# A change to a kernel

A Trainium2 kernel in raw Bass. Each change is traced through the code before it is run; then its result is given, and at the end why.

## The inputs

From the reference program:

~~~python
D_MODEL = 1024
BATCH = 1
SEQ = 256
DEPTH = 2
DEC_BATCH = 1
DEC_SEQ = 32
PAST_LEN = 128
CHUNK = 64
EPS = 1e-6
ROPE_THETA = 10000.0
NEG = -1e30
A_HEADS = 8
A_KV_HEADS = 2
A_GROUP = A_HEADS // A_KV_HEADS
A_HEAD_DIM = 64
WINDOW = 128
WIN_CHUNKS = WINDOW // CHUNK
A_SCALE = A_HEAD_DIM ** -0.5
B_HEADS = 8
B_NOPE = 64
B_ROPE = 32
B_V = 64
B_QK = B_NOPE + B_ROPE
Q_LORA = 256
KV_LORA = 128
B_SCALE = B_QK ** -0.5
Q_BLOCK = 128
MIX_WIDTH = A_HEADS * A_HEAD_DIM + B_HEADS * B_V
S0 = A_HEADS * A_HEAD_DIM
S1 = S0 + A_KV_HEADS * A_HEAD_DIM
S2 = S1 + A_KV_HEADS * A_HEAD_DIM
S3 = S2 + Q_LORA
S4 = S3 + KV_LORA
IN_WIDTH = S4 + B_ROPE
D_FF = 2816
N_EXPERTS = 8
TOP_K = 2
N_DENSE = (DEPTH + 1) // 2
N_MOE = DEPTH // 2
kernel_name = 'hybrid_swa_sink_mla_streaming_step'
~~~

The reference program's inputs, by name, type and shape:

~~~text
x_prompt: float32 [1, 256, 1024]
x_sample: float32 [1, 32, 1024]
cache_swa_k: float32 [2, 1, 128, 2, 64]
cache_swa_v: float32 [2, 1, 128, 2, 64]
cache_mla_ckv: float32 [2, 1, 128, 128]
cache_mla_krope: float32 [2, 1, 128, 32]
ln_attn: float32 [2, 1024]
w_in: float32 [2, 1024, 1184]
a_q_norm: float32 [2, 64]
a_k_norm: float32 [2, 64]
a_sinks: float32 [2, 8]
b_cq_norm: float32 [2, 256]
b_w_uq: float32 [2, 256, 768]
b_ckv_norm: float32 [2, 128]
b_w_ukv: float32 [2, 128, 1024]
b_qn_norm: float32 [2, 64]
b_qr_norm: float32 [2, 32]
b_kn_norm: float32 [2, 64]
b_kr_norm: float32 [2, 32]
w_o: float32 [2, 1024, 1024]
ln_ffn: float32 [2, 1024]
ffn_w_gate: float32 [1, 1024, 2816]
ffn_w_up: float32 [1, 1024, 2816]
ffn_w_down: float32 [1, 2816, 1024]
moe_router: float32 [1, 1024, 8]
moe_w_gate: float32 [1, 8, 1024, 2816]
moe_w_up: float32 [1, 8, 1024, 2816]
moe_w_down: float32 [1, 8, 2816, 1024]
~~~

## The kernel

This version passes the check below. Parts that the changes do not touch are left out, as marked.

~~~python
from contextlib import ExitStack
import concourse.bass as bass
from concourse import mybir
F32 = mybir.dt.float32
F32R = mybir.dt.float32r
I32 = mybir.dt.int32
U32 = mybir.dt.uint32
ALU = mybir.AluOpType
ACT = mybir.ActivationFunctionType
AX_X = mybir.AxisListType.X
P = 128
D = 1024
KD = D // P
SEQ, DEC = 256, 32
TOK = SEQ + DEC
ROWS = [P, P, DEC]
TOFF = [0, P, 2 * P]
CHUNK, WINDOW = 64, 128
HEADS, KVH, HD = 8, 2, 64
GRP = HEADS // KVH
NOPE, ROPE, VD, QK = 64, 32, 64, 96
# ... lines 22 to 26 left out
FT = DFF // P
NE = 8
DEPTH = 2
EPS = 1e-6
A_SCALE, B_SCALE = HD ** -0.5, QK ** -0.5
KEYS = 4
KOFF = [0, 128, 256, 384]
NKEY = 416
KROWS = [P, P, P, DEC]
KT_OF_TILE = [0, 1, 3]
KEYS_OF = [(0, 1), (0, 2), (2, 4)]
# ... lines 38 to 46 stand in the diff
DENSE_PAIRS, MOE_PAIRS = 3, 4
SLOT_W = 2048
ABSENT = 1000.0
CONST = {}
# ... lines 51 to 57 left out
GAIN = {}
# ... lines 59 to 63 left out
GAIN_W = _at
ITEMS = [("k", 2), ("k", 0), ("q", 0), ("k", 1), ("q", 1), ("q", 2), ("k", 3)]
# ... lines 66 to 75 left out
def weight_plan():
# ... lines 77 to 83 left out
            plan += DENSE
            plan += [None] * (-len(plan) % RING)
# ... lines 86 to 115 stand in the diff
    for l in range(DEPTH):
        jobs += [("h", l, t) for t in range(3)]
        jobs += [(kind, l, *n) for kind, *n in FRONT]
# ... lines 119 to 141 left out
def build(nc, a, out, consts):
# ... lines 143 to 145 left out
    for n, key in enumerate(plan):
# ... lines 147 to 152 left out
    before = {}
    for n, key in enumerate(plan):
# ... lines 155 to 159 left out
    for n, key in enumerate(plan):
        if key is not None and key not in DENSE:
            tally[n % RING] += 1
            used_at[key] = tally[n % RING]
    EXPERT = expert_plan()
    unit = {key: u for u, key in enumerate(EXPERT)}
# ... lines 166 to 169 left out
    with ExitStack() as ctx:
        def sb(name, shape, dt=F32):
            return ctx.enter_context(nc.sbuf_tensor(name, shape, dt))
        def sem(name):
            return ctx.enter_context(nc.semaphore(name))
        ring = sb("ring", [P, RING, SLOT_W])
        cst = sb("cst", [P, CONST_W])
        gains = sb("gains", [P, DEPTH, GAIN_W])
        ln_rows = sb("ln_rows", [4 * KD, P])
# ... lines 179 to 185 stand in the diff
        wr = sb("wr", [P, KD, NE])
        yT = sb("yT", [P, 2, 2, TOK])
# ... lines 188 to 193 left out
        slab_w = (nc.sbuf_usable_end - slab_at) // 4 - 32
        sb("slab", [P, slab_w])
        def at(name, offset, shape, dt=F32):
            n = 1
            for s in shape[1:]:
                n *= s
            assert offset + n <= slab_w, (name, offset + n, slab_w)
            return nc.alloc_sbuf_tensor_at(name, shape, dt, offset=slab_at + 4 * offset)
        XN, HT = 0, 3 * D
        PHASE = HT + KD * TOK
        xn = at("xn", XN, [P, 3, D])
        hT = at("hT", HT, [P, KD, TOK])
        w_hi = [at(f"w_hi{i}", PHASE + 2 * SLOT_W * i, [P, SLOT_W], F32R) for i in range(MOE_PAIRS)]
        w_lo = [at(f"w_lo{i}", PHASE + 2 * SLOT_W * i + SLOT_W, [P, SLOT_W], F32R) for i in range(MOE_PAIRS)]
# ... lines 208 to 216 left out
        carve = Carve(PHASE)
# ... lines 218 to 240 left out
        qkb = carve("qkb", 2, HEADS * QK)
        vb = carve("vb", KEYS, HEADS * VD)
# ... lines 243 to 248 stand in the diff
        hT_lo = at("hT_lo", HT, [P, KD, TOK], F32R)
        sg = yT
# ... lines 251 to 280 stand in the diff
        loaded_c = sem("loaded_c")
        loaded_ln = sem("loaded_ln")
        loaded_g = [sem(f"loaded_g{l}") for l in range(DEPTH)]
# ... lines 284 to 294 left out
        xn_ready = sem("xn_ready")
# ... lines 296 to 309 left out
        stored = sem("stored")
        hi_ready = sem("hi_ready")
        lo_ready = sem("lo_ready")
        pair_used = sem("pair_used")
        tok_hi = sem("tok_hi")
        tok_ready = sem("tok_ready")
# ... lines 316 to 340 stand in the diff
        def G(name, l, rows=P):
            at, w = GAIN[name]
            return gains[0:rows, l, at:at + w]
        def pair(key, rows=P):
            p = jobs[key] % 4
            return ps[0:rows, 2 * p:2 * p + 2, :].rearrange("p a b -> p (a b)")
# ... lines 347 to 352 stand in the diff
            eng.wait_ge(bank_free[jobs[key] % 4], jobs[key] // 4 + 1)
        def wait_room(eng, key):
# ... lines 355 to 360 left out
        def norm_no(l, w, t):
            return 3 * (2 * l + w) + t + 1
        def bc(v, n):
            return v.unsqueeze(2).to_broadcast([v.shape[0], v.shape[1], n])
        def bh(v, n):
            return v.unsqueeze(1).to_broadcast([v.shape[0], n, v.shape[1]])
        ND = len(DENSE)
        unit_job = {}
        down_used = {}
        for n, key in enumerate(DENSE):
            if key[0] != "down":
                unit_job[n] = key
            elif key[2] == 5:
# ... lines 374 to 380 stand in the diff
            m = n - DENSE_PAIRS
            if m >= 0:
                if m in unit_job:
                    wait_full(eng, unit_job[m])
                else:
                    eng.wait_ge(pair_used, down_used[m])
        def dense_size(key):
# ... lines 388 to 394 stand in the diff
        @block.sync
        def _(sp):
            for t in range(2):
                sp.dma_start(xres[:, t, :], a["x_prompt"][0, t * P:(t + 1) * P, :]).then_inc(loaded_x, 16)
            sp.dma_start(xres[0:DEC, 2, :], a["x_sample"][0]).then_inc(loaded_x, 16)
            sp.dma_start(cst[:, :], consts).then_inc(loaded_c, 16)
            def source(key):
                kind = key[0]
# ... lines 403 to 425 left out
            for key in plan:
# ... lines 427 to 434 left out
                src, n, w = source(key)
                sp.dma_start(slot(key, n, w), src).then_inc(w_ready[slot_of[key]], 16)
                if key[0] == "uq":
                    if key[1]:
                        wait_full(sp, ("tz", KD - 1))
                    sp.dma_start(w_ukv, a["b_w_ukv"][key[1]]).then_inc(ukv_ready, 16)
            def load_unit(u, e):
# ... lines 442 to 452 stand in the diff
                slot_room(last_in_slot[u])
                load_unit(u, 0)
            def load_expert(j, e):
                after = sp.snap((e + 1) % NE)
                for u in range(RING, len(EXPERT) + RING):
                    sp.wait_ge(lo_ready, j * len(EXPERT) + (ND + u - RING + 1))
# ... lines 459 to 461 left out
            sp.wait_ge(plan_ready, 1)
            rounds = sp.value_load(nround[0:1, 0:1], min_val=1, max_val=ROUNDS)
            with sp.If(rounds > 1):
# ... lines 465 to 470 stand in the diff
            for l in range(DEPTH):
                pool.dma_start(kc[:, l, :], a["cache_swa_k"][l, 0].rearrange("s h d -> s (h d)")).then_inc(loaded_cache, 16)
# ... lines 473 to 478 stand in the diff
                if l == 1:
                    wait_out(pool, ("to", 0, 2))
                for name, (rc, rsn, w) in rot.items():
# ... lines 482 to 487 left out
                    pool.tensor_tensor(rsn[:, :, hw:w], ss[:, :, hw:w], bh(g[:, 0:hw], 2), ALU.mult).then_inc(rot_ready, 1)
                pool.wait_ge(rows_ready, 3 * l + 3)
                for t in range(3):
                    rows = ROWS[t]
# ... lines 492 to 495 left out
                    pool.dma_start(o_c, ckv[0:rows, t, :]).then_inc(stored, 16)
                    pool.dma_start(o_r, kr[0:rows, t, :]).then_inc(stored, 16)
                for t, o_k, o_v in ((1, out["k_p"], out["v_p"]), (2, out["k_s"], out["v_s"])):
# ... lines 499 to 512 stand in the diff
        def _(act):
            A = nc.scalar.activation
            act.dma_start(ln_rows[0:2 * KD, :], a["ln_attn"].rearrange("l (k p) -> (l k) p", p=P)).then_inc(loaded_ln, 16)
            act.dma_start(ln_rows[2 * KD:4 * KD, :], a["ln_ffn"].rearrange("l (k p) -> (l k) p", p=P)).then_inc(loaded_ln, 16)
            act.wait_ge(warm_set, 1)
            def split_hi(src, n, hi, size):
                A(hi[:, 0:size], src[:, 0:size], ACT.Copy).then_inc(hi_ready, 1)
# ... lines 520 to 524 left out
            def moe_hi_part(j, u, first=False):
                s = u % RING
                if first:
# ... lines 528 to 537 stand in the diff
                for t in range(3):
# ... lines 539 to 546 left out
                    A(xn[0:r, t, :], xres[0:r, t, :], ACT.Square, accum_out=ssx[0:r, t:t + 1]).then_inc(sumsq_x, 1)
                    act.wait_ge(sumsq_x, norm_no(l, w, t))
                    A(rtx[0:r, t:t + 1], ssx[0:r, t:t + 1], ACT.Sqrt, bias=C("eps", r), scale=1.0 / D).then_inc(root_x, 1)
            for l in range(DEPTH):
# ... lines 551 to 661 left out
                if l == 0:
# ... lines 663 to 682 left out
                    for n in range(DENSE_PAIRS, ND):
# ... lines 684 to 687 left out
                        if n == DENSE.index(("down", 0, 5)) + DENSE_PAIRS:
# ... lines 689 to 733 stand in the diff
            V = nc.vector
            steps = [0]
            V.memset(warm[:, :], 0.0).then_inc(warm_set, 1)
            def link(ins):
                steps[0] += 1
                ins.then_inc(dve_step, 1)
                dve.wait_ge(dve_step, steps[0])
            dve.wait_ge(ln_done, 1)
            V.tensor_copy(ln_cols[:, :], ps[:, 0, 0:4 * KD]).then_inc(ln_evac, 1)
# ... lines 743 to 749 left out
            def moe_lo_part(j, u, first=False):
                q = u % MOE_PAIRS
                done = ND + u + 1 if first else j * len(EXPERT) + (ND + u + 1)
# ... lines 753 to 783 left out
            for l in range(DEPTH):
# ... lines 785 to 854 left out
                for g in range(STEPS):
# ... lines 856 to 889 left out
                    if g >= 2:
# ... lines 891 to 894 left out
                        c0 = (typ == "b") * 512 + hg * 256
# ... lines 896 to 899 left out
                def add_rows(key, d):
# ... lines 901 to 903 left out
                    free(V.tensor_tensor(xres[0:DEC, 2, d * P:(d + 1) * P], xres[0:DEC, 2, d * P:(d + 1) * P],
                                         v[0:DEC, 2, :], ALU.add), key)
                for d in range(KD):
# ... lines 907 to 917 stand in the diff
                    elif d in SPLIT_AT:
                        moe_lo_part(0, SPLIT_AT.index(d), first=True)
                norm(l, 1)
                if l == 0:
                    for t in range(3):
                        c0, c1 = TOFF[t], TOFF[t] + ROWS[t]
                        dve.wait_ge(tok_hi, t + 1)
                        V.tensor_tensor(hT_lo[:, :, c0:c1], hT[:, :, c0:c1], hT_hi[:, :, c0:c1].bitcast(F32), ALU.subtract)\
                            .then_inc(tok_ready, 1)
# ... lines 927 to 933 left out
                        free(V.tensor_tensor(aa[:, b, :, :], sg[:, b, :, :], u, ALU.mult), ("up", i))
                    def act_low(i):
                        dve.wait_ge(dense_hi, i + 1)
                        V.tensor_tensor(aT_lo[:, 2 * i:2 * i + 2, :], aa[:, i % 2, :, :], aT_hi[:, 2 * i:2 * i + 2, :].bitcast(F32),
                                        ALU.subtract).then_inc(dense_act, 1)
                    for n in range(DENSE_PAIRS, ND):
# ... lines 940 to 943 left out
                        if n == DENSE.index(("down", 0, 5)) + DENSE_PAIRS:
                            for d in range(4):
                                add_rows(("tz", d), d)
# ... lines 947 to 956 stand in the diff
            lp = pair(("router",))
            V.tensor_copy(lg[:, 0:2, :], lp[:, 0:2 * NE].rearrange("p (t e) -> p t e", e=NE))
            free(V.tensor_copy(lg[0:DEC, 2, :], lp[0:DEC, 2 * NE:3 * NE]), ("router",))
# ... lines 960 to 994 left out
            link(V.tensor_scalar(cnt[0:1, 10:11], cnt[0:1, 8:9], 2 * SLOTS + 0.5, 1.0, ALU.is_gt, ALU.add))
            V.tensor_tensor(nround[:, :], cnt[0:1, 9:10], cnt[0:1, 10:11], ALU.add).then_inc(plan_ready, 1)
# ... lines 997 to 1065 stand in the diff
            tr = nc.tensor.transpose
            seen = set()
# ... lines 1068 to 1075 left out
            ident = C("ident")
# ... lines 1077 to 1323 left out
                          start=(u == 0), stop=(u == 2))
            full(ins, key)
# ... lines 1326 to 1432 stand in the diff
        "moe_w_up", "moe_w_down"]
_OUTS = [("y_p", (1, SEQ, D)), ("y_s", (1, DEC, D)), ("k_p", (DEPTH, 1, WINDOW, KVH, HD)), ("v_p", (DEPTH, 1, WINDOW, KVH, HD)),
         ("ckv_p", (DEPTH, 1, SEQ, KL)), ("kr_p", (DEPTH, 1, SEQ, ROPE)), ("k_s", (DEPTH, 1, DEC, KVH, HD)),
         ("v_s", (DEPTH, 1, DEC, KVH, HD)), ("ckv_s", (DEPTH, 1, DEC, KL)), ("kr_s", (DEPTH, 1, DEC, ROPE))]
def shape_constants():
    import numpy as np
    out = np.zeros((P, CONST_W), np.float32)
    def put(name, v):
        at, w = CONST[name]
        out[:, at:at + w] = v
# ... lines 1443 to 1447 left out
    for w, c_name, s_name in ((HD, "c64", "s64"), (ROPE, "c32", "s32")):
        half = w // 2
        inv = np.float32(10000.0) ** (-(np.arange(half, dtype=np.float32) / np.float32(half)))
        for tile in range(2):
            ang = (row + P * tile).astype(np.float32)[:, None] * inv[None, :]
            c, s = np.cos(ang), np.sin(ang)
            at = CONST[c_name][0] + tile * w
# ... lines 1455 to 1483 left out
~~~

## The check

Each version is built for the chip and then run in the instruction-level simulator with its race detector on. The run must end, and the outputs must be finite and agree with the reference within bounds. A version can fail by a data race, a semaphore race, a deadlock, NaN or inf, wrong values, a read of memory that it has not written, or a refusal by the build. The simulator fills memory that was never written with NaN and refuses most reads of bytes that still belong to an earlier tile. The race detector takes semaphore waits and drains, with what follows from them, as order. Queue order serves between TensorE's matmuls and transposes, except in the row-tile case below; on another engine it does not order a compute instruction's write after an earlier compute instruction's read, whatever the distance. It also counts as data races, when nothing orders them, two engines on one PSUM bank and 32-partition quadrant, reads included; two matmuls from different row tiles of one tiling mode into one bank and quadrant; and two Pool instructions in which different Q7 cores both read or both write the same 16 partitions, the cores being counted from each operand's start partition. A wait on an engine's compute instruction covers its earlier compute instructions. Most reads of SBUF or PSUM bytes last written under another tensor's name are refused, padding included.

## Change 1, to the kernel above

~~~diff
--- before.py
+++ after.py
@@ -38,9 +38,11 @@
 SLOTS = P
 ROUNDS = (TOK + SLOTS - 1) // SLOTS
 NJ = NE * ROUNDS
-CW = 512
+CW = 1024
 CHUNKS = (DFF + CW - 1) // CW
 WIDTH = [min(CW, DFF - CW * c) for c in range(CHUNKS)]
+KUNIT = [[2, 2, 2, 2], [2, 2, 2, 2], [2, 2, 1, 1]]
+SPARE = TOK + P
 DW = 2 * P
 DCH = DFF // DW
 RING = 6
@@ -86,30 +88,27 @@
     return plan
 def expert_plan():
     order = []
-    for c in range(CHUNKS + 2):
+    for c in range(CHUNKS + 1):
+        if c == 2:
+            order += [("down", 0, h) for h in range(4)]
         if c < CHUNKS:
-            order += [(m, c, h) for m in ("gate", "up") for h in range(2)]
-        if c >= 2:
-            order += [("down", c - 2, h) for h in range(2)]
-    return order
+            order += [(m, c, h) for m in ("gate", "up") for h in range(4)]
+    return order + [("down", c, h) for c in (1, 2) for h in range(4)]
 def moe_events():
     at = {key: u for u, key in enumerate(expert_plan())}
     ev = {}
-    def put(u, what, c=0):
-        ev.setdefault(u, []).append((what, c))
-    put(at["up", 0, 1] + MOE_PAIRS, "act", 0)
-    put(at["gate", 0, 1] + MOE_PAIRS, "scatter", 0)
-    put(at["gate", 0, 1] + MOE_PAIRS, "scatter", 1)
-    put(at["up", 0, 1] + MOE_PAIRS + 1, "scatter", 2)
-    for c in range(1, CHUNKS):
-        put(at["up", c, 1] + MOE_PAIRS, "act", c)
-        if c == 1:
-            put(at["up", 1, 1] + MOE_PAIRS, "slots")
-        put((at["up", 1, 1] if c == 1 else at["down", c - 2, 1]) + MOE_PAIRS, "turned", c - 1)
-    put(at["up", 2, 1] + MOE_PAIRS + 2, "picks")
-    put(at["down", CHUNKS - 3, 1] + MOE_PAIRS + 1, "tokens")
-    put(at["down", CHUNKS - 3, 1] + MOE_PAIRS + 1, "turned", CHUNKS - 1)
-    put(at["down", CHUNKS - 1, 1] + MOE_PAIRS, "output")
+    def put(key, what, c=0):
+        ev.setdefault(at[key] + MOE_PAIRS, []).append((what, c))
+    put(("gate", 0, 1), "picks")
+    for c in range(CHUNKS):
+        put(("gate", c, 3), "silu", c)
+        put(("up", c, 3), "act", c)
+    put(("up", 0, 3), "table")
+    put(("gate", 1, 1), "turned", 0)
+    put(("gate", 2, 1), "turned", 1)
+    put(("up", 2, 3), "tokens")
+    put(("down", 1, 1), "turned", 2)
+    put(("down", 2, 3), "output")
     return ev
 def psum_plan():
     jobs = []
@@ -179,7 +178,8 @@
         ln_cols = sb("ln_cols", [P, 4 * KD])
         xres = sb("xres", [P, 3, D])
         ssx = sb("ssx", [P, 3])
-        warm = sb("warm", [P, 1])
+        warm = sb("warm", [P, 2])
+        tick = sb("tick", [P, 3])
         rtx = sb("rtx", [P, 3])
         rsx = sb("rsx", [P, 3])
         kc, vc, ckvc, krc = (sb("cache_" + n, [P, DEPTH, w]) for n, w in (("k", KVH * HD), ("v", KVH * HD), ("ckv", KL), ("kr", ROPE)))
@@ -243,6 +243,7 @@
         qTb = carve("qTb", HEADS, TOK)
         kTb = carve("kTb", HEADS, NKEY)
         mx, mm, nb, dsk, es, rsum, den, rden = (carve(n, 2, 4) for n in ("mx", "mm", "nb", "dsk", "es", "rsum", "den", "rden"))
+        attention_end = carve.at
         carve = Carve(PHASE + 2 * SLOT_W * DENSE_PAIRS)
         w_ukv = yT[:, :, :, :].rearrange("p a b c -> p (a b c)")[:, 0:HEADS * (NOPE + VD)]
         hT_hi = at("hT_hi", XN, [P, KD, TOK], F32R)
@@ -251,30 +252,34 @@
         aa = carve("aa", 2, 2, TOK)
         aT_hi = carve("aT_hi", FT, TOK, dt=F32R)
         aT_lo = carve("aT_lo", FT, TOK, dt=F32R)
-        xn_lo = at("xn_lo", XN, [P, 3, D], F32R)
         over = Carve(HT)
         xg_hi = over("xg_hi", KD, SLOTS, dt=F32R)
         xg_lo = over("xg_lo", KD, SLOTS, dt=F32R)
         assert over.at <= PHASE
         carve = Carve(PHASE + 2 * SLOT_W * MOE_PAIRS)
-        xn_hi = carve("xn_hi", 3, D, dt=F32R)
         lg, mx8, idf, oh1, oh2, member, goh, gtmp = (carve(n, 3, NE) for n in ("lg", "mx8", "idf", "oh1", "oh2", "member", "goh", "gtmp"))
         dlt = carve("dlt", 3, 4)
         gate = carve("gate", 3, NJ + 1)
         posn = carve("posn", 3, NJ)
         possel = carve("possel", 3, NJ + 1)
         cnt = carve("cnt", 16)
-        pick = carve("pick", 3, SLOTS, dt=F32R)
-        gcol = carve("gcol", 4)
-        gslot = carve("gslot", 1)
-        pickT = carve("pickT", TOK, dt=F32R)
-        xg = yT[:, :, :, :].rearrange("p a b c -> p (a b c)")[:, 0:KD * SLOTS].rearrange("p (k c) -> p k c", k=KD)
-        sgm = gains[:, :, :].rearrange("p l w -> p (l w)")[:, 0:2 * CW].rearrange("p (a b) -> p a b", a=2)
-        act_m = carve("act_m", 2, CW)
+        pcol = carve("pcol", 2)
+        prow = carve("prow", P)
+        pick = carve("pick", 3, SLOTS)
+        tag = carve("tag", 3, 3)
+        next_gate = carve("next_gate", 3)
+        slot_gate = carve("slot_gate", 1)
+        next_row = carve("next_row", 1, dt=U32)
+        slot_row = carve("slot_row", 1, dt=U32)
+        xr = carve("xr", D)
+        sgm = gains[:, :, :].rearrange("p l w -> p (l w)")[:, 0:CW]
+        xs = at("xs", carve.at, [P, 3, D])
+        act_m = carve("act_m", CW)
         am_hi = carve("am_hi", 2, CW // P, SLOTS, dt=F32R)
         am_lo = carve("am_lo", 2, CW // P, SLOTS, dt=F32R)
-        y_hi = carve("y_hi", D, dt=F32R)
-        y_lo = carve("y_lo", D, dt=F32R)
+        y_out = carve("y_out", D)
+        ln_wide = at("ln_wide", carve.at - D, [P, D])
+        spare = ln_wide
         ps = ctx.enter_context(nc.psum_tensor("ps", [P, 8, 512], F32))
         warm_set = sem("warm_set")
         loaded_x = sem("loaded_x")
@@ -316,25 +321,33 @@
         dense_hi = sem("dense_hi")
         dense_act = sem("dense_act")
         pick_ready = sem("pick_ready")
-        gathered = sem("gathered")
-        xg_rows = sem("xg_rows")
+        table_full = sem("table_full")
+        table_out = sem("table_out")
+        gate_out = sem("gate_out")
+        row_moved = sem("row_moved")
+        spare_set = sem("spare_set")
+        spare_rows = sem("spare_rows")
+        scaled = sem("scaled")
+        rows_saved = sem("rows_saved")
+        wide_in = sem("wide_in")
+        xr_full = sem("xr_full")
+        xgT_full = sem("xgT_full")
         xg_high = sem("xg_high")
         xg_ready = sem("xg_ready")
-        gu_full = [sem("gu_full0"), sem("gu_full1")]
+        gate_full = sem("gate_full")
+        up_full = sem("up_full")
         silu_done = sem("silu_done")
-        gu_free = [sem("gu_free0"), sem("gu_free1")]
-        pickT_full = sem("pickT_full")
-        pickT_free = sem("pickT_free")
+        act_done = sem("act_done")
         aT_full = sem("aT_full")
         aT_high = sem("aT_high")
-        aT_free = sem("aT_free")
+        aT_out = sem("aT_out")
         y_full = sem("y_full")
-        y_high = sem("y_high")
-        y_free = sem("y_free")
-        sc_full = sem("sc_full")
-        sc_free = sem("sc_free")
-        last_full = sem("last_full")
-        moe_done = sem("moe_done")
+        y_taken = sem("y_taken")
+        y_added = sem("y_added")
+        all_added = sem("all_added")
+        result_out = sem("result_out")
+        xs_rows = nc.dram_tensor("xs_rows", (SPARE, D), F32, kind="Internal").ap()
+        sum_rows = nc.dram_tensor("sum_rows", (SPARE, D), F32, kind="Internal").ap()
         def C(name, rows=P):
             at, w = CONST[name]
             return cst[0:rows, at:at + w]
@@ -347,6 +360,8 @@
         def slot(key, n, w):
             s = slot_of[key]
             return ring[:, s, 0:n * w].rearrange("p (n w) -> p n w", n=n)
+        def wide(b, rows=P):
+            return ps[0:rows, b:b + 2, :].rearrange("p a b -> p (a b)")
         def wait_full(eng, key):
             eng.wait_ge(bank_full[jobs[key] % 4], jobs[key] // 4 + 1)
         def wait_out(eng, key):
@@ -374,7 +389,6 @@
                 unit_job[n] = ("dn", key[1], 1)
             else:
                 down_used[n] = 5 * key[1] + key[2] + 1
-        SC_BANKS = (0, 4, 4)
         SPLIT_AT = (2, 3, 5)
         DOWN_USED = 10
         def wait_pair(eng, n):
@@ -388,7 +402,20 @@
             return SLOT_W if key[0] != "down" or key[2] < 5 else SLOT_W // 2
         def moe_size(u):
             kind, c, h = EXPERT[u % len(EXPERT)]
-            return 4 * WIDTH[c] if kind != "down" else WIDTH[c] // P // 2 * D
+            return 2 * WIDTH[c] if kind != "down" else KUNIT[c][h] * D
+        unit_frees = {}
+        n_used = 0
+        for u, (kind, c, h) in enumerate(EXPERT):
+            if kind != "down" and h == 3:
+                unit_frees[u] = (gate_full if kind == "gate" else up_full, CHUNKS, c + 1, 0)
+            elif u == len(EXPERT) - 1:
+                unit_frees[u] = (y_full, 1, 1, 0)
+            else:
+                n_used += 1
+                unit_frees[u] = (pair_used, None, n_used, DOWN_USED)
+        unit_frees = {u: (s_, n_used if per is None else per, n, base) for u, (s_, per, n, base) in unit_frees.items()}
+        def in_use(ins, u):
+            ins.then_inc(unit_frees[u][0], 1)
         GAINS_IN = 16 * len(GAIN)
         CACHES_IN = 16 * (1 + 4 * DEPTH)
         block = ctx.enter_context(nc.Block())
@@ -442,11 +469,11 @@
                 kind, c, h = EXPERT[u]
                 s = u % RING
                 if kind != "down":
-                    n, wd = 4, WIDTH[c]
-                    src = a["moe_w_" + kind][0, bass.ds(e, 1)].rearrange("o (k p) n -> p (o k) n", p=P)[:, 4 * h:4 * h + 4, CW * c:CW * c + wd]
+                    n, wd = 2, WIDTH[c]
+                    src = a["moe_w_" + kind][0, bass.ds(e, 1)].rearrange("o (k p) n -> p (o k) n", p=P)[:, 2 * h:2 * h + 2, CW * c:CW * c + wd]
                 else:
-                    n, wd = WIDTH[c] // P // 2, D
-                    k0 = 4 * c + n * h
+                    n, wd = KUNIT[c][h], D
+                    k0 = CW // P * c + sum(KUNIT[c][0:h])
                     src = a["moe_w_down"][0].rearrange("e (k p) n -> p (e k) n", p=P)[:, bass.ds(e * FT + k0, n), :]
                 sp.dma_start(ring[:, s, 0:n * wd].rearrange("p (n w) -> p n w", n=n), src).then_inc(w_ready[s], 16)
             for u in range(RING):
@@ -465,6 +492,9 @@
                 with sp.Fori(1, rounds) as r:
                     with sp.Fori(0, NE) as e:
                         load_expert(r * NE + e, e)
+            sp.wait_ge(all_added, 1)
+            sp.dma_start(out["y_p"][0], sum_rows[0:SEQ, :]).then_inc(result_out, 16)
+            sp.dma_start(out["y_s"][0], sum_rows[SEQ:TOK, :]).then_inc(result_out, 16)
         @block.gpsimd
         def _(pool):
             pool.dma_start(wr[:, :, :], a["moe_router"][0].rearrange("(k p) e -> p k e", p=P)).then_inc(loaded_cache, 16)
@@ -473,6 +503,10 @@
                 pool.dma_start(vc[:, l, :], a["cache_swa_v"][l, 0].rearrange("s h d -> s (h d)")).then_inc(loaded_cache, 16)
                 pool.dma_start(ckvc[:, l, :], a["cache_mla_ckv"][l, 0]).then_inc(loaded_cache, 16)
                 pool.dma_start(krc[:, l, :], a["cache_mla_krope"][l, 0]).then_inc(loaded_cache, 16)
+            pool.memset(spare[:, :], 0.0).then_inc(spare_set, 1)
+            pool.wait_ge(spare_set, 1)
+            pool.dma_start(xs_rows[TOK:SPARE, :], spare[:, :]).then_inc(spare_rows, 16)
+            pool.dma_start(sum_rows[TOK:SPARE, :], spare[:, :]).then_inc(spare_rows, 16)
             pool.wait_ge(loaded_c, 16)
             for l in range(DEPTH):
                 pool.wait_ge(loaded_g[l], GAINS_IN)
@@ -499,14 +533,49 @@
                     rows = ROWS[t]
                     pool.dma_start(o_k[l, 0].rearrange("s h d -> s (h d)"), ka[0:rows, t, :]).then_inc(stored, 16)
                     pool.dma_start(o_v[l, 0].rearrange("s h d -> s (h d)"), v_sb[0:rows, t, :]).then_inc(stored, 16)
+            pool.dma_start(ln_wide[:, :], a["ln_ffn"][1:2, :].to_broadcast([P, D])).then_inc(wide_in, 16)
+            pool.wait_ge(wide_in, 16)
+            for t in range(3):
+                r = ROWS[t]
+                pool.wait_ge(xn_ready, norm_no(1, 1, t))
+                pool.dma_start(sum_rows[TOFF[t]:TOFF[t] + r, :], xres[0:r, t, :]).then_inc(rows_saved, 16)
+                pool.tensor_tensor(xs[0:r, t, :], xn[0:r, t, :], ln_wide[0:r, :], ALU.mult).then_inc(scaled, 1)
+            for t in range(3):
+                pool.wait_ge(scaled, t + 1)
+                pool.dma_start(xs_rows[TOFF[t]:TOFF[t] + ROWS[t], :], xs[0:ROWS[t], t, :]).then_inc(rows_saved, 16)
+            def hold(i):
+                pool.tensor_tensor(tick[:, i:i + 1], C("ident")[:, 0:1], C("ident")[:, 0:1], ALU.mult)
+            def fetch_rows():
+                pool.indirect_dma_start(xr[:, :], None, xs_rows, bass.IndirectOffsetOnAxis(next_row[:, 0:1], 0)).then_inc(xr_full, 16)
+            def move_rows():
+                pool.tensor_copy(slot_row[:, :], next_row[:, :])
+                pool.tensor_copy(slot_gate[:, :], next_gate[:, 0:1]).then_inc(row_moved, 1)
             pool.wait_ge(plan_ready, 1)
             rounds = pool.value_load(nround[0:1, 0:1], min_val=1, max_val=ROUNDS)
             surplus = [pool.snap(rounds * (NE * per_expert * 16) + 16 * (base_fills[s] + 1)) for s in range(MOE_PAIRS, RING)]
-            pool.wait_ge(moe_done, 3)
-            for t in range(2):
-                pool.dma_start(out["y_p"][0, t * P:(t + 1) * P, :], xres[:, t, :]).then_inc(stored, 16)
-            pool.dma_start(out["y_s"][0], xres[0:DEC, 2, :]).then_inc(stored, 16)
-            pool.wait_ge(stored, 16 * (DEPTH * 10 + 3))
+            pool.wait_ge(spare_rows, 32)
+            pool.wait_ge(rows_saved, 16 * 6)
+            pool.wait_ge(table_out, 1)
+            fetch_rows()
+            move_rows()
+            with pool.Fori(0, rounds) as r_:
+                with pool.Fori(0, NE) as e:
+                    j = pool.snap(r_ * NE + e)
+                    pool.wait_ge(table_out, j + 2)
+                    pool.wait_ge(xgT_full, j + 1)
+                    hold(0)
+                    fetch_rows()
+                    pool.wait_ge(y_taken, j + 2)
+                    hold(1)
+                    pool.indirect_dma_start(sum_rows, bass.IndirectOffsetOnAxis(slot_row[:, 0:1], 0), y_out[:, :], None,
+                                            compute_op=ALU.add).then_inc(y_added, 16)
+                    pool.wait_ge(y_added, 16 * j + 16)
+                    pool.wait_ge(xr_full, 16 * j + 32)
+                    hold(2)
+                    move_rows()
+            pool.memset(spare[:, 0:1], 0.0).then_inc(all_added, 1)
+            pool.wait_ge(stored, 16 * (DEPTH * 10))
+            pool.wait_ge(result_out, 32)
             for s, fills_ in zip(range(MOE_PAIRS, RING), surplus):
                 pool.wait_ge(w_ready[s], fills_)
         @block.scalar
@@ -528,10 +597,8 @@
                     act.wait_ge(w_ready[s], 16 * (base_fills[s] + u // RING + 1))
                 else:
                     act.wait_ge(w_ready[s], j * (16 * per_expert) + 16 * (base_fills[s] + u // RING + 1))
-                    if u - MOE_PAIRS < len(EXPERT) - 1:
-                        act.wait_ge(pair_used, j * (len(EXPERT) - 1) + (DOWN_USED + u - MOE_PAIRS + 1))
-                    else:
-                        act.wait_ge(y_full, j + 1)
+                    freed, per, n, base = unit_frees[u - MOE_PAIRS]
+                    act.wait_ge(freed, j * per + (base + n))
                 split_hi(ring[:, s, :], u, w_hi[u % MOE_PAIRS], moe_size(u))
             def norm(l, w):
                 A(warm[:, 0:1], warm[:, 0:1], ACT.Sqrt)
@@ -689,45 +756,42 @@
                             down_out(0)
                         dense_hi_part(n)
                     down_out(1)
-            for t in range(3):
-                act.wait_ge(xn_ready, norm_no(1, 1, t))
-                wait_full(act, ("hf", 1, t))
-                A(xn_hi[0:ROWS[t], t, :], xn[0:ROWS[t], t, :], ACT.Copy).then_inc(tok_hi, 1)
             act.wait_ge(pair_diff, 1)
             A(dlt[:, :, 1:2], dlt[:, :, 0:1], ACT.Exp).then_inc(pair_exp, 1)
             act.wait_ge(plan_ready, 1)
             rounds = act.value_load(nround[0:1, 0:1], min_val=1, max_val=ROUNDS)
             def tokens_high(count):
-                act.wait_ge(xg_rows, count)
-                A(xg_hi[:, :, :], xg[:, :, :], ACT.Copy).then_inc(xg_high, 1)
+                act.wait_ge(xgT_full, count)
+                A(xg_hi[:, :, :], wide(4).rearrange("p (k c) -> p k c", c=P), ACT.Copy).then_inc(xg_high, 1)
+            A(warm[:, 1:2], warm[:, 0:1], ACT.Copy).then_inc(y_taken, 1)
             tokens_high(1)
             with act.Fori(0, rounds) as r_:
                 with act.Fori(0, NE) as e:
                     j = act.snap(r_ * NE + e)
                     A(warm[:, 0:1], warm[:, 0:1], ACT.Silu)
                     def silu(c):
-                        q = c % 2
-                        act.wait_ge(gu_full[q], j * 3 + (c // 2 + 1))
-                        A(sgm[:, q, 0:WIDTH[c]], ps[:, 2 * (1 - q), 0:WIDTH[c]], ACT.Silu).then_inc(silu_done, 1)
+                        act.wait_ge(gate_full, j * CHUNKS + (c + 1))
+                        if c:
+                            act.wait_ge(act_done, j * CHUNKS + c)
+                        A(sgm[:, 0:WIDTH[c]], wide(0)[:, 0:WIDTH[c]], ACT.Silu).then_inc(silu_done, 1)
                     def chunk_high(c):
-                        b, w = c % 2, WIDTH[c] // P
+                        w = WIDTH[c] // P
                         act.wait_ge(aT_full, j * CHUNKS + (c + 1))
-                        A(am_hi[:, b, 0:w, :], ps[:, 5 if b == 0 else 4, 0:w * P].rearrange("p (k c) -> p k c", k=w),
-                          ACT.Copy).then_inc(aT_high, 1)
-                    def output_high():
-                        act.wait_ge(pickT_free, j + 1)
+                        A(am_hi[:, c % 2, 0:w, :], wide(4)[:, 0:w * P].rearrange("p (k c) -> p k c", k=w), ACT.Copy).then_inc(aT_high, 1)
+                    def output():
+                        act.wait_ge(row_moved, j + 1)
                         act.wait_ge(y_full, j + 1)
-                        A(y_hi[:, :], ps[:, 6:8, :].rearrange("p a c -> p (a c)"), ACT.Copy, scale=gslot[:, 0:1]).then_inc(y_high, 1)
+                        A(y_out[:, :], wide(6), ACT.Copy, scale=slot_gate[:, 0:1]).then_inc(y_taken, 1)
                     for u in range(MOE_PAIRS, len(EXPERT) + MOE_PAIRS):
                         for what, c in MOE_EVENTS.get(u, ()):
-                            if what == "act":
+                            if what == "silu":
                                 silu(c)
                             elif what == "turned":
                                 chunk_high(c)
                             elif what == "tokens":
                                 tokens_high(j + 2)
                             elif what == "output":
-                                output_high()
+                                output()
                         moe_hi_part(j, u)
         @block.vector
         def _(dve):
@@ -907,11 +971,14 @@
                     add_rows(("ty", l, d), d)
                     if l == 1 and d == 4:
                         dve.wait_ge(stored, 16 * 20)
-                        V.memset(y_hi[:, :].bitcast(F32), 0.0)
-                        V.memset(y_lo[:, :].bitcast(F32), 0.0)
-                        V.memset(pickT[:, :].bitcast(F32), 0.0).then_inc(y_free, 1)
-                        V.memset(possel[:, :, NJ:NJ + 1], -ABSENT)
+                        V.memset(possel[:, :, :], -ABSENT)
                         V.memset(lg[:, :, :], 0.0)
+                        V.memset(tag[:, :, 2:3], -ABSENT)
+                        link(V.tensor_tensor(prow[:, :], C("ident"), C("iota"), ALU.mult))
+                        link(V.reduce_sum(pcol[:, 0:1], prow[:, :], AX_X))
+                        for t in range(3):
+                            V.tensor_scalar(tag[:, t, 1:2], pcol[:, 0:1], float(TOFF[t]), None, ALU.add)
+                        V.tensor_scalar(pcol[:, 1:2], pcol[:, 0:1], float(TOK), None, ALU.add)
                         link(V.memset(gate[:, :, NJ:NJ + 1], 0.0))
                     if d in SPLIT_AT and l == 0:
                         dense_lo_part(SPLIT_AT.index(d))
@@ -947,10 +1014,6 @@
                         dense_lo_part(n)
                     for d in range(4, KD):
                         add_rows(("tz", d), d)
-            for t in range(3):
-                r = ROWS[t]
-                dve.wait_ge(tok_hi, 3 + t + 1)
-                V.tensor_tensor(xn_lo[0:r, t, :], xn[0:r, t, :], xn_hi[0:r, t, :].bitcast(F32), ALU.subtract).then_inc(tok_ready, 1)
             for u in range(3, MOE_PAIRS):
                 moe_lo_part(0, u, first=True)
             wait_full(dve, ("router",))
@@ -997,69 +1060,48 @@
             dve.wait_ge(plan_ready, 1)
             rounds = dve.value_load(nround[0:1, 0:1], min_val=1, max_val=ROUNDS)
             def picks(col):
-                for t in range(3):
-                    r = ROWS[t]
-                    V.tensor_copy(gcol[0:r, t:t + 1], gate[0:r, t, col])
-                for t in range(3):
-                    r = ROWS[t]
-                    ins = V.tensor_scalar(pick[0:r, t, :], C("iota", r), possel[0:r, t, col], None, ALU.is_equal)
-                ins.then_inc(pick_ready, 1)
-            def tokens(count):
-                dve.wait_ge(gathered, count)
-                c0 = KD * 3
-                V.tensor_tensor(xg[:, :, :], ps[:, 0:2, :].rearrange("p a (k c) -> p (a k) c", c=P),
-                                bc(ln_cols[:, c0:c0 + KD], SLOTS), ALU.mult).then_inc(xg_rows, 1)
+                V.tensor_copy(tag[:, :, 0:1], gate[:, :, col])
+                V.tensor_tensor(pick[:, :, :], bh(C("iota"), 3), possel[:, :, col].to_broadcast([P, 3, SLOTS]), ALU.is_equal)\
+                    .then_inc(pick_ready, 1)
+            def table(count):
+                dve.wait_ge(table_full, count)
+                V.tensor_copy(next_gate[:, :], ps[:, 4, 0:3]).then_inc(gate_out, 1)
+                dve.wait_ge(gate_out, count)
+                V.scalar_tensor_tensor(out=next_row[:, :], in0=next_gate[:, 2:3], scalar=pcol[:, 1:2], in1=next_gate[:, 1:2],
+                                       op0=ALU.add, op1=ALU.max).then_inc(table_out, 1)
+            def tokens_low(count):
                 dve.wait_ge(xg_high, count)
-                V.tensor_tensor(xg_lo[:, :, :], xg[:, :, :], xg_hi[:, :, :].bitcast(F32), ALU.subtract).then_inc(xg_ready, 1)
-            def add_tile(t, banks):
-                r = ROWS[t]
-                return V.tensor_tensor(xres[0:r, t, :], xres[0:r, t, :], ps[0:r, banks:banks + 2, :].rearrange("p a c -> p (a c)"), ALU.add)
+                V.tensor_tensor(xg_lo[:, :, :], wide(4).rearrange("p (k c) -> p k c", c=P), xg_hi[:, :, :].bitcast(F32), ALU.subtract)\
+                    .then_inc(xg_ready, 1)
             picks(slice(0, 1))
-            tokens(1)
+            table(1)
+            tokens_low(1)
             with dve.Fori(0, rounds) as r_:
                 with dve.Fori(0, NE) as e:
                     j = dve.snap(r_ * NE + e)
                     def activations(c):
-                        q = c % 2
                         dve.wait_ge(silu_done, j * CHUNKS + (c + 1))
-                        V.tensor_tensor(act_m[:, q, 0:WIDTH[c]], sgm[:, q, 0:WIDTH[c]], ps[:, 2 * (1 - q) + 1, 0:WIDTH[c]],
-                                        ALU.mult).then_inc(gu_free[q], 1)
+                        dve.wait_ge(up_full, j * CHUNKS + (c + 1))
+                        V.tensor_tensor(act_m[:, 0:WIDTH[c]], sgm[:, 0:WIDTH[c]], wide(2)[:, 0:WIDTH[c]], ALU.mult).then_inc(act_done, 1)
                     def chunk_low(c):
-                        b, w = c % 2, WIDTH[c] // P
+                        w = WIDTH[c] // P
                         dve.wait_ge(aT_high, j * CHUNKS + (c + 1))
-                        V.tensor_tensor(am_lo[:, b, 0:w, :], ps[:, 5 if b == 0 else 4, 0:w * P].rearrange("p (k c) -> p k c", k=w),
-                                        am_hi[:, b, 0:w, :].bitcast(F32), ALU.subtract).then_inc(aT_free, 1)
-                    def scatter(t):
-                        dve.wait_ge(sc_full, j * 3 + (t + 1))
-                        add_tile(t, SC_BANKS[t]).then_inc(sc_free, 1)
-                    def slots():
-                        dve.wait_ge(pickT_full, j + 1)
-                        V.tensor_copy(gslot[:, :], ps[:, 4, TOK:TOK + 1])
-                        V.tensor_copy(pickT[:, :], ps[:, 4, 0:TOK]).then_inc(pickT_free, 1)
-                    def output_low():
-                        dve.wait_ge(y_high, j + 1)
-                        V.scalar_tensor_tensor(out=y_lo[:, :], in0=ps[:, 6:8, :].rearrange("p a c -> p (a c)"), scalar=gslot[:, 0:1],
-                                               in1=y_hi[:, :].bitcast(F32), op0=ALU.mult, op1=ALU.subtract).then_inc(y_free, 1)
+                        V.tensor_tensor(am_lo[:, c % 2, 0:w, :], wide(4)[:, 0:w * P].rearrange("p (k c) -> p k c", k=w),
+                                        am_hi[:, c % 2, 0:w, :].bitcast(F32), ALU.subtract).then_inc(aT_out, 1)
                     for u in range(MOE_PAIRS, len(EXPERT) + MOE_PAIRS):
                         for what, c in MOE_EVENTS.get(u, ()):
                             if what == "act":
                                 activations(c)
                             elif what == "turned":
                                 chunk_low(c)
-                            elif what == "scatter":
-                                scatter(c)
-                            elif what == "slots":
-                                slots()
                             elif what == "picks":
                                 picks(bass.ds(j + 1, 1))
+                            elif what == "table":
+                                dve.wait_ge(row_moved, j + 1)
+                                table(j + 2)
                             elif what == "tokens":
-                                tokens(j + 2)
-                            elif what == "output":
-                                output_low()
+                                tokens_low(j + 2)
                         moe_lo_part(j, u)
-            for t in range(3):
-                dve.wait_ge(last_full, t + 1)
-                add_tile(t, SC_BANKS[t]).then_inc(moe_done, 1)
         @block.tensor
         def _(pe):
             mm_ = nc.tensor.matmul
@@ -1326,107 +1368,93 @@
             pe.wait_ge(plan_ready, 1)
             rounds = pe.value_load(nround[0:1, 0:1], min_val=1, max_val=ROUNDS)
             PARTS = ((0, 0), (0, 1), (1, 0))
-            def gather(count):
+            def table(count):
                 pe.wait_ge(pick_ready, count)
+                for t in range(3):
+                    ins = mm_(ps[:, 4, 0:3], pick[:, t, :], tag[:, t, :], start=(t == 0), stop=(t == 2))
+                ins.then_inc(table_full, 1)
+            def turn_rows(count):
+                pe.wait_ge(xr_full, 16 * count)
                 for k in range(KD):
-                    for t in range(3):
-                        for m, x in enumerate((xn_hi, xn_lo)):
-                            ins = mm_(ps[:, k // 4, (k % 4) * P:(k % 4 + 1) * P], x[0:ROWS[t], t, k * P:(k + 1) * P],
-                                      pick[0:ROWS[t], t, :], start=(t == 0 and m == 0), stop=(t == 2 and m == 1))
-                ins.then_inc(gathered, 1)
-            def scatter(t, done, first_inc=None):
-                for h in range(2):
-                    for m, y in enumerate((y_hi, y_lo)):
-                        ins = mm_(ps[0:ROWS[t], SC_BANKS[t] + h, :], pickT[:, TOFF[t]:TOFF[t] + ROWS[t]],
-                                  y[:, 512 * h:512 * h + 512], start=(m == 0), stop=(m == 1))
-                        if first_inc is not None and h == 0 and m == 0:
-                            ins.then_inc(first_inc, 1)
-                ins.then_inc(done, 1)
-            pe.wait_ge(tok_ready, 6)
-            gather(1)
+                    ins = tr(ps[:, 4 + k // 4, (k % 4) * P:(k % 4 + 1) * P], xr[:, k * P:(k + 1) * P], ident)
+                ins.then_inc(xgT_full, 1)
+            table(1)
+            pe.wait_ge(table_out, 1)
+            turn_rows(1)
             with pe.Fori(0, rounds) as r_:
                 with pe.Fori(0, NE) as e:
                     j = pe.snap(r_ * NE + e)
                     def wait_unit(u):
                         pe.wait_ge(lo_ready, j * len(EXPERT) + (ND + u + 1))
-                    def gate_up(c, parts=(0, 1)):
-                        q = c % 2
-                        if c >= 2:
-                            pe.wait_ge(gu_free[q], j * 3 + c // 2)
-                        for m in parts:
-                            for k in range(KD):
-                                u = unit[("gate", "up")[m], c, k // 4]
-                                if k % 4 == 0:
-                                    wait_unit(u)
-                                w = [x[u % MOE_PAIRS][:, 0:4 * WIDTH[c]].rearrange("p (k c) -> p k c", k=4) for x in (w_hi, w_lo)]
+                    def project(kind, c, h):
+                        u, wd = unit[kind, c, h], WIDTH[c]
+                        b = 0 if kind == "gate" else 2
+                        wait_unit(u)
+                        w = [x[u % MOE_PAIRS][:, 0:2 * wd].rearrange("p (k c) -> p k c", k=2) for x in (w_hi, w_lo)]
+                        for k in (2 * h, 2 * h + 1):
+                            for c0 in range(0, wd, 512):
+                                c1 = min(c0 + 512, wd)
                                 for n, (wp, xp) in enumerate(PARTS):
-                                    ins = mm_(ps[:, 2 * (1 - q) + m, 0:WIDTH[c]], (xg_hi, xg_lo)[xp][:, k, :], w[wp][:, k % 4, :],
+                                    ins = mm_(ps[:, b + c0 // 512, 0:c1 - c0], (xg_hi, xg_lo)[xp][:, k, :], w[wp][:, k % 2, c0:c1],
                                               start=(k == 0 and n == 0), stop=(k == KD - 1 and n == 2))
-                                if k % 4 == 3 and not (m == 1 and k == KD - 1):
-                                    ins.then_inc(pair_used, 1)
-                        if 1 in parts:
-                            ins.then_inc(gu_full[q], 1)
+                        in_use(ins, u)
                     def turn_chunk(c):
-                        b, w = c % 2, WIDTH[c] // P
-                        pe.wait_ge(gu_free[b], j * 3 + (c // 2 + 1))
-                        if c == 1:
-                            pe.wait_ge(pickT_free, j + 1)
-                        if c >= 2:
-                            pe.wait_ge(aT_free, j * CHUNKS + (c - 1))
+                        pe.wait_ge(act_done, j * CHUNKS + (c + 1))
+                        w = WIDTH[c] // P
                         for k in range(w):
-                            ins = tr(ps[:, 5 if b == 0 else 4, k * P:(k + 1) * P], act_m[:, b, k * P:(k + 1) * P], ident)
+                            ins = tr(ps[:, 4 + k // 4, (k % 4) * P:(k % 4 + 1) * P], act_m[:, k * P:(k + 1) * P], ident)
                         ins.then_inc(aT_full, 1)
-                    def down(c):
-                        b, n = c % 2, WIDTH[c] // P // 2
-                        pe.wait_ge(aT_free, j * CHUNKS + (c + 1))
-                        for k in range(2 * n):
-                            u = unit["down", c, k // n]
-                            if k % n == 0:
-                                wait_unit(u)
-                            w = [x[u % MOE_PAIRS][:, 0:n * D].rearrange("p (k c) -> p k c", k=n) for x in (w_hi, w_lo)]
-                            first, last = (c == 0 and k == 0), (c == CHUNKS - 1 and k == 2 * n - 1)
-                            for h in range(2):
+                    def down(c, h):
+                        u, n = unit["down", c, h], KUNIT[c][h]
+                        k0 = sum(KUNIT[c][0:h])
+                        wait_unit(u)
+                        w = [x[u % MOE_PAIRS][:, 0:n * D].rearrange("p (k c) -> p k c", k=n) for x in (w_hi, w_lo)]
+                        first, last = c == 0 and h == 0, u == len(EXPERT) - 1
+                        for k in range(n):
+                            for half in range(2):
                                 for i, (wp, xp) in enumerate(PARTS):
-                                    ins = mm_(ps[:, 6 + h, :], (am_hi, am_lo)[xp][:, b, k, :], w[wp][:, k % n, 512 * h:512 * h + 512],
-                                              start=(first and i == 0), stop=(last and i == 2))
-                                    if c + 2 < CHUNKS and k == 0 and h == 0 and i == 0:
-                                        ins.then_inc(pair_used, 1)
-                            if k % n == n - 1:
-                                ins.then_inc(y_full if last else pair_used, 1)
+                                    ins = mm_(ps[:, 6 + half, :], (am_hi, am_lo)[xp][:, c % 2, k0 + k, :],
+                                              w[wp][:, k, 512 * half:512 * half + 512],
+                                              start=(first and k == 0 and i == 0), stop=(last and k == n - 1 and i == 2))
+                        in_use(ins, u)
                     pe.wait_ge(xg_ready, j + 1)
-                    gate_up(0, (0,))
-                    pe.wait_ge(y_free, j + 1)
-                    scatter(0, sc_full)
-                    scatter(1, sc_full)
-                    gate_up(0, (1,))
-                    pe.wait_ge(sc_free, j * 3 + 2)
-                    scatter(2, sc_full, pair_used)
-                    gate_up(1)
-                    pe.wait_ge(sc_free, j * 3 + 3)
-                    for t in range(3):
-                        ins = tr(ps[:, 4, TOFF[t]:TOFF[t] + ROWS[t]], pick[0:ROWS[t], t, :].bitcast(F32), ident[0:ROWS[t], 0:ROWS[t]])
-                        if t == 0:
-                            ins.then_inc(pair_used, 1)
-                    for t in range(3):
-                        ins = mm_(ps[:, 4, TOK:TOK + 1], pick[0:ROWS[t], t, :].bitcast(F32), gcol[0:ROWS[t], t:t + 1],
-                                  start=(t == 0), stop=(t == 2))
-                    ins.then_inc(pickT_full, 1)
+                    for h in range(4):
+                        project("gate", 0, h)
+                    for h in range(4):
+                        project("up", 0, h)
+                    table(j + 2)
+                    pe.wait_ge(silu_done, j * CHUNKS + 1)
+                    project("gate", 1, 0)
+                    project("gate", 1, 1)
+                    pe.wait_ge(table_out, j + 2)
                     turn_chunk(0)
-                    for c in range(2, CHUNKS):
-                        gate_up(c)
-                        down(c - 2)
-                        turn_chunk(c - 1)
-                    pe.wait_ge(gu_free[1], j * 3 + 3)
-                    gather(j + 2)
-                    turn_chunk(CHUNKS - 1)
-                    down(CHUNKS - 2)
-                    down(CHUNKS - 1)
-            pe.wait_ge(y_free, rounds * NE + 1)
-            pe.wait_ge(xg_ready, rounds * NE + 1)
-            for t in range(3):
-                if t == 2:
-                    pe.wait_ge(moe_done, 2)
-                scatter(t, last_full)
+                    project("gate", 1, 2)
+                    project("gate", 1, 3)
+                    for h in range(4):
+                        project("up", 1, h)
+                    pe.wait_ge(aT_out, j * CHUNKS + 1)
+                    pe.wait_ge(y_taken, j + 1)
+                    for h in range(4):
+                        down(0, h)
+                    pe.wait_ge(silu_done, j * CHUNKS + 2)
+                    project("gate", 2, 0)
+                    project("gate", 2, 1)
+                    turn_chunk(1)
+                    project("gate", 2, 2)
+                    project("gate", 2, 3)
+                    for h in range(4):
+                        project("up", 2, h)
+                    pe.wait_ge(aT_out, j * CHUNKS + 2)
+                    turn_rows(j + 2)
+                    down(1, 0)
+                    down(1, 1)
+                    pe.wait_ge(xg_ready, j + 2)
+                    turn_chunk(2)
+                    down(1, 2)
+                    down(1, 3)
+                    pe.wait_ge(aT_out, j * CHUNKS + 3)
+                    for h in range(4):
+                        down(2, h)
 _INS = ["x_prompt", "x_sample", "cache_swa_k", "cache_swa_v", "cache_mla_ckv", "cache_mla_krope", "ln_attn", "w_in",
         "a_q_norm", "a_k_norm", "a_sinks", "b_cq_norm", "b_w_uq", "b_ckv_norm", "b_w_ukv", "b_qn_norm", "b_qr_norm",
         "b_kn_norm", "b_kr_norm", "w_o", "ln_ffn", "ffn_w_gate", "ffn_w_up", "ffn_w_down", "moe_router", "moe_w_gate",
~~~

### Trace

**1. Diff in order.**
- CW becomes 1024, so CHUNKS=3 and WIDTH=[1024,1024,768]; KUNIT is new and SPARE=416.
- `expert_plan` and `moe_events` have a new order of units and events.
- `warm` widens to [P,2]; `tick` is new; `attention_end` is recorded.
- The MoE carve drops xn_hi, pickT and y_hi/y_lo. It gains pcol, prow, tag, next_row, slot_row, xr, xs and y_out, plus `ln_wide`, which `spare` also names.
- Semaphores are replaced; DRAM gains xs_rows and sum_rows.
- `wide` and `unit_frees` are new; the loads are resized.
- SP stores the result.
- Pool fills spare rows, scales tokens, gathers and scatter-adds.
- ACT, DVE and PE bodies are rewritten over banks 0-1 (gate), 2-3 (up), 4-5 (table, rows, turned chunks) and 6-7 (y).

**2. Unit counts.** Gate0 is 0-3, up0 4-7, gate1 8-11, up1 12-15, down0 16-19, gate2 20-23, up2 24-27, down1 28-31, down2 32-35. That is 36 units, a multiple of 6 and of 4. A slot holds 2*1024=2048 words at most, which is SLOT_W. Down chunk 2 has 2+2+1+1=6 k-tiles, and 768/128=6.

**3. Is each weight pair released correctly?** `n_used` ends at 36-6-1=29, base 10. At j=0, u=4 waits `pair_used` 11, given by gate0 h0. u=7 waits `gate_full` 1, given by gate0 h3. u=39 waits `y_full` j+1. PE runs units in EXPERT order, so the counts mean what they name.

**4. Do the engines wait in a circle?** DVE runs `picks` at u=5, then `act 0` and `table` at u=11. PE's `table(j+2)` follows up0, whose last unit 7 was split at DVE u=7. DVE then needs `row_moved` j+1: at j=0 the prologue gives 1; at a middle j it comes at the end of Pool's trip j-1. That trip needs `y_taken` j+1, from ACT's output of j-1, which needs only `row_moved` j and `y_full` j. PE's `turn_chunk(0)` waits `table_out` j+2, reached at u=11, with units 8 and 9 split before. `tokens` at u=31 needs `turn_rows(j+2)`, after unit 27. PE's `xg_ready` j+2 comes after units 28 and 29, split before u=31. No cycle. The last trip, j=23, uses column NJ=24, which exists.

**5. PSUM bank order.**
- Gate1 waits `silu_done` 1; gate2 waits 2.
- Up1 follows `turn_chunk(0)` with `act_done` 1; up2 follows `act_done` 2.
- Banks 4-5: `table` follows `xg_ready`, `turn_chunk(0)` follows `table_out`, `turn_rows` follows `aT_out` 2, `turn_chunk(2)` follows `xg_ready` j+2, and the next trip follows `aT_out` 3.
- Banks 6-7: `y_taken` j+1 guards down0.

ACT and DVE reads of one bank are chained by `xg_high` and `aT_high`. Every reuse has its wait.

**6. Pool loop buffers.** Is `next_row` overwritten while the first gather reads it? DVE's second `table` waits `table_full` 2, and PE gave that after `xr_full` 16. Is `slot_row` read by the scatter before its copy landed? Pool waits `y_taken` j+2, ACT's output waited `row_moved` j+1, and that covers the earlier copy. ACT rewrites `y_out` only after `row_moved`, which follows `y_added`. xr is refilled after `xgT_full` j+1.

**7. Row numbers.** A filled slot gives max(-1000+288+p, row)=row. An empty one gives 288+p, at most 415, inside 416 rows and unique within a scatter. Gate and possel rows 32-127 of tile 2 now matter; possel is memset whole, but the lines writing gate there are left out.

**8. Overlays, with addresses in words from the slab.** PHASE=3072+8*288=5376. The MoE carve starts at 5376+16384=21760. Eight [3,8] buffers give 21952; dlt 21964; gate 22039; posn 22111; possel 22186; cnt 22202; pcol and prow 22332; pick 22716; tag and the small ones 22731; xr 23755. Then act_m ends at 24779, am_hi at 26827, am_lo at 28875 and y_out at 29899, leaving aside any rounding in `Carve`. xs is 3072 words over act_m and am_hi, exactly; it is read under its own name, and `rows_saved` 96 precedes the first fetch. So `ln_wide`, `spare` and y_out cover 28875..29899.

The dense carve starts at 5376+12288=17664. aa ends at 18816, aT_hi at 25152 and aT_lo at 31488. aT_lo therefore contains all of `spare`.

**9. Who orders the reads of `spare`?** Pool at kernel start runs `pool.memset(spare[:, :], 0.0)`, waits `spare_set`, then issues two DMAs, `xs_rows[TOK:SPARE, :]` and `sum_rows[TOK:SPARE, :]`, both reading `spare` and incrementing `spare_rows`. The only wait is `pool.wait_ge(spare_rows, 32)`, placed after `plan_ready`, near the end.

Meanwhile layer 0's `act_low` on DVE writes `aT_lo[:, 2 * i:2 * i + 2, :]`. For i=6, columns 12 and 13 are words 28608..29184, partly inside `spare`. Its printed wait is `dense_hi`. No engine has waited on `spare_rows` by then. A hidden wait on layer 0's `stored` would cover later DMAs of Pool, but the Trainium skill's DMA page says completion is not FIFO per issuing engine.

**10. A second pair on the same bytes.** `pool.dma_start(ln_wide[:, :], a["ln_ffn"]...)` writes the very tensor `spare` names, also before `spare_rows` is waited. Read and write are separate DMAs of one queue; the same page gives no order of completion between them. This pair does not depend on the address sum. In real time the early DMAs would long be over, so the stored zeros would likely be right, but order by elapsed time is not what the detector takes.

**11. Other uses of the region.** The final `pool.memset(spare[:, 0:1], 0.0)` follows `y_added`, so the last scatter has read y_out. The ln_wide DMA follows `rows_ready` of layer 1, which lies after the dense phase, so PE's reads of aT_lo are past. Whether it meets live attention buffers depends on `attention_end`, whose size is in omitted lines.

**12. Weighing.** The loop itself closes on counts, banks and buffers. The fault that stands is the missing completion wait on the early reads of `spare`, met first by DVE's write of aT_lo in layer 0 and again by the ln_wide load. It holds on every schedule if DMA completion counts only through its semaphore. The doubt is whether the detector treats Pool's DMA queue as ordered. The forecast is a data race.

Verdict before the run: it fails with a data race (chance of passing: 35 in 100).

### Result

The version passed the check. It also gave the right result on a Trainium2 chip.

## Why change 1 passed

A near version failed with a data race:

~~~text
RaceCondition: Single-core race (core 0)
READ(warm) without proper synchronization with prior op WRITE(warm) which is Activation instruction #381, but this READ is only synchronized with Activation instructions through #380.
Prior Instruction I-1726 : ACT Activation out=[dt.float32@warm_set:[[1, 128], [1, 1]]] in=[dt.float32@warm_set:[[1, 128], [1, 1]], 0, 1, 0] func=ActivationFunctionType.Copy  update:S[y_taken]++1
Current Instruction I-1739 : ACT Activation out=[dt.float32@warm_set:[[1, 128], [1, 1]]] in=[dt.float32@warm_set:[[1, 128], [1, 1]], 0, 1, 0] func=ActivationFunctionType.Silu 
~~~

From that version to this one (the hunks that bear on the fault; 5 others are left out):

~~~diff
--- before.py
+++ after.py
@@ -179,5 +179,6 @@
         xres = sb("xres", [P, 3, D])
         ssx = sb("ssx", [P, 3])
-        warm = sb("warm", [P, 1])
+        warm = sb("warm", [P, 2])
+        tick = sb("tick", [P, 3])
         rtx = sb("rtx", [P, 3])
         rsx = sb("rsx", [P, 3])
@@ -757,5 +764,5 @@
                 act.wait_ge(xgT_full, count)
                 A(xg_hi[:, :, :], wide(4).rearrange("p (k c) -> p k c", c=P), ACT.Copy).then_inc(xg_high, 1)
-            A(warm[:, 0:1], warm[:, 0:1], ACT.Copy).then_inc(y_taken, 1)
+            A(warm[:, 1:2], warm[:, 0:1], ACT.Copy).then_inc(y_taken, 1)
             tokens_high(1)
             with act.Fori(0, rounds) as r_:
~~~

The place that could most easily break is the scratch tensor `warm`. ACT's prologue gives the first `y_taken` with a dummy Copy; the next ACT use of `warm` is the trip's `A(warm[:, 0:1], warm[:, 0:1], ACT.Silu)`. Between them `tokens_high(1)` waits `xgT_full` 1, which comes from Pool's first `fetch_rows()` and PE's `turn_rows(1)`. Neither waits for `y_taken`, so nothing carries the Copy's completion back to ACT.

In the near version the Copy wrote `warm[:, 0:1]`. The message names the pair: I-1726, ACT instruction #381, the Copy with `update:S[y_taken]++1`, and I-1739, the Silu, synchronized only through #380. The deciding rule comes from the message: ACT's queue order does not order a read after its own earlier write.

This version keeps `A(warm[:, 1:2], warm[:, 0:1], ACT.Copy)` with `warm` widened to `[P, 2]`. No printed line reads column 1, so that write has no later reader; `V.memset(warm[:, :], 0.0)` fills both columns. The Copy's read of column 0 before Silu's write was not reported, and no printed wait explains that.

The near run isolates neither `hold` nor `result_out`: each alone is not run.

The trace in hindsight. Steps 9 and 10 turned into the forecast. The overlap of `spare` with aT_lo recounts correctly, but the missing `spare_rows` wait was expected to be reported, with the doubt that step 12 names. The check says "A wait on an engine's compute instruction covers its earlier compute instructions", and Pool increments `rot_ready` after issuing both DMAs. That rule names compute instructions, so it does not cover the two DMAs; the pass does not show which wait did.

Step 10 is right that the DMA page gives no order of completion between the two DMAs, but it leaves out what that page does give. Within one queue of one SDMA engine, when a later descriptor completes, an earlier one has finished reading, though not writing. The early DMAs only read `spare`. The same sentence weakens step 9's dismissal of a `stored` wait. The passing version contains these lines, and its chip result was right.

No step visited the ACT Copy and Silu on `warm`, the pair that failed nearby; step 1 only noted the width. The printed column indices and the waits in `tokens_high` would have shown why the columns differ.

To carry over. When an ACT dummy instruction is added to raise a semaphore, check whether a later ACT instruction reads the bytes it writes without a wait that covers it. For a DMA suspected of racing, separate its read from its write before citing completion order.
